# A change to a kernel

A Trainium2 kernel in raw Bass. Each change is traced through the code before it is run; then its result is given, and at the end why.

## The inputs

From the reference program:

~~~python
D_MODEL = 2048
BATCH = 1
SEQ = 256
DEPTH = 2
N_HEADS = 32
HEAD_DIM = 64
SWA_KV_HEADS = 4
SWA_WINDOW = 128
Q_BLOCK = 128
NSA_KV_HEADS = 4
CMP_LEN = 32
CMP_STRIDE = 16
CMP_HIDDEN = 512
SEL_LEN = 64
SEL_TOPK = 16
NSA_WINDOW = 512
D_FF = 5632
CONV_WIDTH = 3
RMS_EPS = 1e-6
MASK_VALUE = -1e30
FORCE_VALUE = 1e30
N_MIXERS = 2
N_SWA_LAYERS = (DEPTH + 1) // 2
N_NSA_LAYERS = DEPTH // 2
SWA_IN = N_HEADS * HEAD_DIM + 2 * SWA_KV_HEADS * HEAD_DIM
NSA_IN = N_HEADS * HEAD_DIM + 6 * NSA_KV_HEADS * HEAD_DIM + 3 * N_HEADS
F32 = jnp.float32
kernel_name = 'hybrid_swa_sink_nsa_convffn'
_drawn_inputs = setup_inputs
def setup_inputs(seed: int = 0) -> dict:
    key = jax.random.key(seed)
    ks = iter(jax.random.split(key, 32))
    def rnd(shape, scale):
        return jax.random.normal(next(ks), shape, jnp.float32) * scale
    HD = N_HEADS * HEAD_DIM
    return {
        'x': rnd((BATCH, SEQ, D_MODEL), 1.0),
        'norm_g': 1.0 + rnd((DEPTH, 4, D_MODEL), 0.02),
        'swa_w_in': rnd((N_SWA_LAYERS, D_MODEL, SWA_IN), D_MODEL ** -0.5),
        'swa_b_in': rnd((N_SWA_LAYERS, SWA_IN), 0.02),
        'swa_sinks': rnd((N_SWA_LAYERS, N_HEADS), 0.5),
        'swa_w_o': rnd((N_SWA_LAYERS, HD, D_MODEL), HD ** -0.5),
        'swa_b_o': rnd((N_SWA_LAYERS, D_MODEL), 0.02),
        'nsa_w_in': rnd((N_NSA_LAYERS, D_MODEL, NSA_IN), D_MODEL ** -0.5),
        'nsa_cmp_pe': rnd((N_NSA_LAYERS, 2, CMP_LEN, HEAD_DIM), 0.1),
        'nsa_cmp_w1': rnd((N_NSA_LAYERS, 2, CMP_LEN * HEAD_DIM, CMP_HIDDEN), (CMP_LEN * HEAD_DIM) ** -0.5),
        'nsa_cmp_b1': rnd((N_NSA_LAYERS, 2, CMP_HIDDEN), 0.02),
        'nsa_cmp_w2': rnd((N_NSA_LAYERS, 2, CMP_HIDDEN, HEAD_DIM), CMP_HIDDEN ** -0.5),
        'nsa_cmp_b2': rnd((N_NSA_LAYERS, 2, HEAD_DIM), 0.02),
        'nsa_w_o': rnd((N_NSA_LAYERS, HD, D_MODEL), HD ** -0.5),
        'ffn_w_gate': rnd((DEPTH, D_MODEL, D_FF), D_MODEL ** -0.5),
        'ffn_w_up': rnd((DEPTH, D_MODEL, D_FF), D_MODEL ** -0.5),
        'ffn_conv_w': rnd((DEPTH, CONV_WIDTH, D_FF), CONV_WIDTH ** -0.5),
        'ffn_conv_b': rnd((DEPTH, D_FF), 0.02),
        'ffn_w_down': rnd((DEPTH, D_FF, D_MODEL), D_FF ** -0.5),
    }
def setup_inputs(seed=0):
    import zlib
    import numpy as np
    out = dict(_drawn_inputs(seed))
    spreads = {}
    factors = {'nsa_cmp_b1': 6.862, 'nsa_cmp_b2': 4.131, 'ffn_conv_b': 3.557}
    for name, (base, spread) in spreads.items():
        noise = np.random.default_rng([zlib.crc32(name.encode()), seed]).standard_normal(out[name].shape)
        drawn = base * np.exp(spread * noise) if base else spread * noise
        out[name] = jnp.asarray(drawn.astype(out[name].dtype))
    for name, factor in factors.items():
        out[name] = (out[name] * factor).astype(out[name].dtype)
    return out
~~~

## The kernel

This version passes the check below. Parts that the changes do not touch are left out, as marked.

~~~python
from contextlib import ExitStack
import numpy as np
import concourse.bass as bass
from concourse import mybir
F32 = mybir.dt.float32
F32R = mybir.dt.float32r
ALU = mybir.AluOpType
ACT = mybir.ActivationFunctionType
P = 128
S = 256
D = 2048
F = 5632
HD = 64
NH = 32
GROUPS = 4
HPG = NH // GROUPS
KT = D // P
FT = F // P
UNIT = 512
UT = UNIT // P
NF = F // UNIT
CK = 2
CW = CK * UNIT
RING = 4
CH = KT // CK
# ... lines 26 to 31 left out
FAR = 1e30
NO_KEY = 1e20
CAUSAL = S // 2 * 3
TT = S // P
NP = 16
KV0, Q0, O0, FF0, DN0 = 0, 1, 5, 9, 31
KC1, KS1, KW1, WK1, WV1, Q1, O1, FF1, DN1 = 35, 36, 37, 38, 39, 40, 44, 48, 70
UNITS = 74
MIXED = [(KS1, c) for c in range(4)] + [(u, c + d) for c in range(4) for u, d in ((KS1, 4), (WK1, 0))]
# ... lines 41 to 49 stand in the diff
FIRST_PRODUCTS = (9, 2, 3)
OUT_PARTS = [(0, 2), (2, 4), (4, 6), (6, 7), (7, 8)]
# ... lines 52 to 67 left out
def attention_items(layer):
    if layer == 0:
        return [(i, "swa") for i in range(HPG)]
    return [(0, "cmp")] + [(2 * p + h, k) for p in range(HPG // 2) for k in ("sel", "win") for h in range(2)]
def attention_pairs(layer):
# ... lines 73 to 92 stand in the diff
            return c.enter_context(nc.sbuf_tensor(name, [P] + shape if isinstance(shape, list) else shape, dt))
# ... lines 94 to 100 stand in the diff
        raw = sb("raw", [RING, CW])
# ... lines 102 to 108 stand in the diff
        diag = sb("diag", [TT, P])
        rnorm = sb("rnorm", [S])
        g_sb = sb("g_sb", [8, KT])
# ... lines 112 to 146 left out
        with ExitStack() as c:
            with ExitStack() as c2:
                xT = sb("xT", [KT, S], F32, c2)
            with ExitStack() as c2:
                os_ = sb("os", [KT, 2 * S], F32R, c2)
# ... lines 152 to 156 left out
            with ExitStack() as c2:
                qg = sb("qg", [UT, S], F32, c2)
# ... lines 159 to 166 left out
            with ExitStack() as c2:
                scored = sb("scored", [2, 2, CAUSAL], F32, c2)
            sb("hold_kv", [8 * S], F32, c)
            k_dup = sb("k_dup", [2, GROUPS, S], F32, c)
# ... lines 171 to 175 left out
            own_head = sb("own_head", [HPG], F32, c)
            gates = sb("gates", [TT, 96], F32, c)
            dist = sb("dist", [CAUSAL], F32, c)
# ... lines 179 to 189 stand in the diff
            total = sb("total", [2, 2, TT], F32, c)
            recip = sb("recip", [2, 2, TT], F32, c)
# ... lines 192 to 205 left out
        half_ready, evacuated = sem("half_ready"), sem("evacuated")
# ... lines 207 to 211 left out
        q_scaled = sem("q_scaled")
# ... lines 213 to 218 left out
        r_spread, rnorm_ready = sem("r_spread"), sem("rnorm_ready")
# ... lines 220 to 222 left out
        scores_ready, scores_read, exp_ready = sem("scores_ready"), sem("scores_read"), sem("exp_ready")
        total_ready, recip_ready, probs_ready = sem("total_ready"), sem("recip_ready"), sem("probs_ready")
        probs_turned, turned_copied = sem("probs_turned"), sem("turned_copied")
        o_ready, o_hi_ready, o_read = sem("o_ready"), sem("o_hi_ready"), sem("o_read")
# ... lines 227 to 242 left out
        def items_before(layer, g=0):
            return (0 if layer == 0 else GROUPS * HPG) + g * len(attention_items(layer))
# ... lines 245 to 250 left out
        def group_pair(layer, m):
            return divmod(m, len(attention_pairs(layer)))
        def pair_heads(layer, m):
            return attention_pairs(layer)[group_pair(layer, m)[1]]
        def pair_item(layer, m):
            return attention_items(layer)[pair_heads(layer, m)[0]]
# ... lines 257 to 259 left out
        def items_through(layer, m):
            return item(layer, m, -1) + 1
        def scaled_item(layer, m, h):
            g, n = group_pair(layer, m)
            return item(layer, m, h) if layer == 0 else item(layer, m, h) - (g + 1)
# ... lines 265 to 271 left out
        PAIRS = [GROUPS * len(attention_pairs(layer)) for layer in range(2)]
# ... lines 273 to 334 left out
        def _(pool):
# ... lines 336 to 359 left out
            def bias_tables(layer):
# ... lines 361 to 364 left out
                for i in range(HPG):
                    slope = float(np.exp2(np.float32(-8.0 * (i + 1) / NH)))
                    step(nc.gpsimd.tensor_scalar(bias[:, i, :], dist[:], slope, 1.0, ALU.mult, ALU.mult))
                    causal(bias[:, i, :], layer == 0).then_inc(bias_ready, 1)
                if layer == 1:
# ... lines 370 to 385 left out
                    nc.gpsimd.affine_select(out=own_head[:], in_=own_head[:], compare_op=ALU.is_ge, fill=0.0,
                                            base=NP - 1, pattern=[[NP, HPG]], channel_multiplier=-1).then_inc(cmp_made, 1)
                    pool.wait_ge(cmp_made, 1)
            def mask_values(g):
                if g > 0:
                    last_sel = g * len(attention_pairs(1)) - 2
                    pool.wait_ge(o_ready, items_through(1, last_sel))
# ... lines 393 to 396 left out
            for layer in range(2):
                if layer == 1:
                    pool.wait_ge(chunk_used, first_chunk(KC1))
                    nc.gpsimd.memset(blocks[0][:, :, :, GROUPS * NC:HD].bitcast(F32), 0.0).then_inc(pads_ready, 1)
                    nc.gpsimd.memset(blocks[1][:, :, :, GROUPS * NC:HD].bitcast(F32), 0.0).then_inc(pads_ready, 1)
                bias_tables(layer)
                if layer == 1:
                    pool.wait_ge(gates_ready, 1)
                    pool.wait_ge(vc_rep_ready, 1)
# ... lines 406 to 422 stand in the diff
                                c = 3 * HPG * g + 3 * i + {"sel": 1, "win": 2}[kind]
                                ins = nc.gpsimd.tensor_scalar(e, e, r, gates[:, t, c:c + 1], ALU.mult, ALU.mult)
                        ins.then_inc(probs_ready, 1)
                def next_bias(m):
# ... lines 427 to 429 left out
                    for h, s in enumerate(pair_heads(layer, m)):
                        i, kind = attention_items(layer)[s]
                        if kind == "sel":
                            continue
                        pool.wait_ge(scores_read, item(layer, m, h) + 1)
                        pool.sem_inc(passed_pool, 1)
                        t = bias_c[:].rearrange("p a b n -> p (a b n)") if kind == "cmp" else bias[:, i, :]
                        nc.gpsimd.tensor_scalar(t, t, 0.25, 1.0, ALU.mult, ALU.mult).then_inc(bias_ready, 1)
# ... lines 438 to 444 stand in the diff
                nc.gpsimd.tensor_copy(cw[:].rearrange("p a b -> p (a b)"), conv_sb[:, layer, 0, :]).then_inc(cw_ready, 1)
# ... lines 446 to 450 left out
        def _(pe):
            mm = nc.tensor.matmul
            def chunk(c, last_c, g, slot, u, rhs, width, kt0, at, tile_before=None, spread=0):
                w = width
                for j in range(CK):
                    first, final = c == 0 and j == 0, c == last_c and j == CK - 1
                    r = rhs(kt0 + j)
                    def high(t):
                        cols = slice(j * UNIT + t * P, j * UNIT + (t + 1) * P)
                        return mm(sets[set_of(u)][:, t, 0:2 * w], whi[:, slot, cols], r, start=first, stop=final)
                    def low(t):
                        cols = slice(j * UNIT + t * P, j * UNIT + (t + 1) * P)
                        return mm(sets[set_of(u)][:, t, w:2 * w], wlo[:, slot, cols], r[:, 0:w], start=False, stop=False)
                    for t in range(UT + 1):
                        if t < UT:
                            if tile_before and t % CK == 0:
                                tile_before(c * UT + j * CK + t // CK)
                            if c == 0 and j == 0 and at is not None:
                                pe.wait_ge(evacuated, at + t)
                            if c == 0 and j == 0 and t == UT - 1 and spread:
                                pe.wait_ge(rnorm_ready, spread + 1)
                            if j == 0 and t == 0:
                                pe.wait_ge(lo_ready, g + 1)
                        if final:
                            if t < UT:
                                low(t)
                            if t > 0:
                                last = high(t - 1)
                        else:
                            if t < UT:
                                high(t)
                            if t > 0:
                                last = low(t - 1)
                last.then_inc(chunk_used, 1)
            def unit(u, source, lp=None, width=S, waits=None, tile_before=None, after_chunk=None, spread=0):
# ... lines 486 to 488 left out
                at = None if v is None else more_e + (UT * v + 1)
# ... lines 490 to 497 left out
            def token_chunk(u, k, source, c, g, tile_before=None):
                n = CHF if source is hid else CH
                for j in range(CK):
                    kt = CK * c + j
                    cols = slice(j * UNIT, (j + 1) * UNIT)
                    first, final = c == 0 and j == 0, c == n - 1 and j == CK - 1
                    turns = [(t, i) for t in range(TT) for i in range(3)] if final else \
                        [(t, i) for i in range(3) for t in range(TT)]
                    for m, (t, i) in enumerate(turns):
# ... lines 507 to 513 stand in the diff
                        w = wlo if i == 1 else whi
                        ins = mm(sets[0][:, CK * (k % 2) + t, :], source[:, kt, part], w[:, g % RING, cols],
                                 start=first and i == 0, stop=final and i == 2)
# ... lines 517 to 519 left out
            def token_unit(u, k, source, waits=None):
                for c in range(CHF if source is hid else CH):
                    if waits:
                        waits(c)
# ... lines 524 to 529 stand in the diff
            def turn_x(n, c):
# ... lines 531 to 584 left out
            def q_chunk(u, c, g, banks, tile_before=None):
                slot = g % RING
# ... lines 587 to 593 stand in the diff
                    for n, (t, i) in enumerate(turns):
# ... lines 595 to 606 stand in the diff
                        w = (wlo if i == 2 else whi)[:, slot, cols]
                        ins = mm(sets[0][:, banks[t // 2], (t % 2) * S:(t % 2 + 1) * S], w, r[:, S:2 * S] if i == 1 else r[:, 0:S],
                                 start=kt == 0 and i == 0 and t % 2 == 0, stop=kt == KT - 1 and i == 2 and t % 2 == 1)
                        if kt == KT - 1 and (t, i) == (1, 2) and u not in (KS1, KW1):
# ... lines 611 to 618 stand in the diff
                        waits(c)
                    q_chunk(u, c, first_chunk(u) + c, q_banks(u), tile_before)
                    if after_chunk:
                        after_chunk(c)
# ... lines 623 to 638 stand in the diff
                                ins = mm(b[:, t * P + p * 2 * NP:t * P + (p + 1) * 2 * NP], qg[:, p, t * P:(t + 1) * P],
                                         kc_all[:, g * 2 * NP:(g + 1) * 2 * NP], start=True, stop=True)
                        ins.then_inc(scores_ready, 1)
                        return
                    if kind == "swa":
                        pe.wait_ge(evacuated, UT * (q0 + g) + i // 2 + 1)
# ... lines 645 to 653 stand in the diff
                    if s >= 1:
                        pe.wait_ge(turned_copied, s)
                    if pair_item(layer, m)[1] == "cmp":
                        pe.wait_ge(cmp_probs, group_pair(layer, m)[0] + 1)
                        for t in range(TT):
                            ins = nc.tensor.transpose(ps_turned[:, t * P:(t + 1) * P],
# ... lines 660 to 676 stand in the diff
                            pe.wait_ge(v_staged, g + 1)
                        ins = mm(ps_o[:, 0:S], vc_g[:, p].rearrange("p b d -> p (b d)"), turned_c[:],
                                 start=True, stop=False)
                    if kind == "cmp":
# ... lines 681 to 700 stand in the diff
                    for f in range(2):
                        ins = nc.tensor.transpose(sets[1][:, b, tt * S + f * P:tt * S + (f + 1) * P],
                                                  v_raw[:, which, f, tt * P:(tt + 1) * P], ident[:])
                ins.then_inc(v_turned, 1)
            def compress_chunk(u, c, g):
                n = u - WK1
                if c == 0:
                    pe.wait_ge(block_ready, n + 1)
                    pe.wait_ge(pads_ready, n + 1)
                    pe.wait_ge(evacuated, UT * (KC1 + 1))
                pe.wait_ge(lo_ready, g + 1)
                for j in range(CK):
                    kt = CK * c + j
                    both = blocks[n][:, kt].rearrange("p a b -> p (a b)")
                    cols = slice(j * UNIT, (j + 1) * UNIT)
# ... lines 716 to 725 left out
            def gate_products(c):
                o = sets[1][0:96, 1, :]
                if c == 0:
                    pe.wait_ge(wg_ready, 1)
                    pe.wait_ge(evacuated, UT * (KC1 + 1))
# ... lines 731 to 852 left out
        def _(act):
# ... lines 854 to 959 left out
            def y_evac(u, n, k):
                biased = O0 <= u < O0 + 4
                def evac():
                    for t in range(TT):
                        act.wait_ge(y_first if t == 0 else chunk_used, 4 * n + k + 1 if t == 0 else end_of(u))
                        src = sets[0][:, CK * (k % 2) + t, :]
                        if biased:
                            act.wait_ge(evacuated, UT * u + CK * (t + 1))
# ... lines 968 to 972 left out
                        dst = unread[:, t, :].rearrange("p (a f) -> p a f", a=CK) if biased else unread[:, t, :]
# ... lines 974 to 990 stand in the diff
                    if kind == "cmp":
                        act.wait_ge(cmp_step, g * 6 + 3)
# ... lines 993 to 1022 stand in the diff
                for tile in range(CH * UT):
# ... lines 1024 to 1039 left out
            for layer in range(2):
# ... lines 1041 to 1043 left out
                else:
                    prenorm(2, 4, KC1)
                    def kc_evac():
                        act.dma_start(wg_raw[:], w_gates).then_inc(late_in, 16)
                        act.dma_start(w2k_sb[:, :, 0:HD], w2[:, 0]).then_inc(late_in, 16)
                        act.dma_start(w2k_sb[:, :, HD:P], w2[:, 0]).then_inc(late_in, 16)
# ... lines 1050 to 1052 left out
                def block_high(n):
                    act.wait_ge(block_built, n + 1)
                    A(blocks[n][:, :, 0, 0:GROUPS * NC], block_f[:], ACT.Copy).then_inc(block_hi, 1)
                def gate_weights_high():
                    act.wait_ge(late_in, 64)
                    A(wg_split[:, :, 0, :], wg_raw[:], ACT.Copy).then_inc(wg_hi, 1)
# ... lines 1059 to 1184 left out
        def _(dve):
# ... lines 1186 to 1311 left out
            def norms(n, u_last, gain, u=None):
# ... lines 1313 to 1317 left out
                def last_y():
# ... lines 1319 to 1321 left out
                    else:
                        dve.wait_ge(evacuated, UT * (u_last + 1))
# ... lines 1324 to 1354 left out
            def spread_to_rnorm(n):
                dve.wait_ge(r_spread, n + 1)
                if n == 0:
                    V.tensor_copy(post_rows[0:5 * KT, :], norm_banks[0][0:5 * KT, UT - 1, S:S + P]).then_inc(rows_turned, 1)
                V.tensor_copy(rnorm[:], norm_banks[n][:, UT - 1, 0:S]).then_inc(rnorm_ready, 1)
                dve.wait_ge(rnorm_ready, n + 1)
            def times_r(u, t, k):
                dve.wait_ge(evacuated, UT * (u + 1))
# ... lines 1363 to 1380 stand in the diff
                        dve.wait_ge(cmp_step, g * 6 + 1)
                        V.tensor_scalar(low_c[:], low_c[:], NO_KEY, None, ALU.min).then_inc(cmp_step, 1)
                        dve.wait_ge(cmp_step, g * 6 + 2)
                        V.tensor_tensor(probs_c[:], probs_c[:], low_c[:].unsqueeze(3).to_broadcast([P, TT, HPG, NP]),
                                        ALU.subtract).then_inc(cmp_step, 1)
                        return
                    dve.sem_inc(passed_dve, 1)
                    ends = (0, P, CAUSAL)
# ... lines 1389 to 1402 stand in the diff
                        dve.wait_ge(cmp_step, g * 6 + 4)
                        V.tensor_scalar(sum_c[:], sum_c[:], 1e-30, None, ALU.max).then_inc(cmp_step, 1)
                        dve.wait_ge(cmp_step, g * 6 + 5)
                        V.reciprocal(sum_c[:], sum_c[:]).then_inc(recip_ready, 1)
                        dve.wait_ge(recip_ready, items_through(layer, m))
                        gates_c = gates[:].rearrange("p t (h k) -> p t h k", k=3)[:, :, g * HPG:(g + 1) * HPG, 0]
                        V.tensor_tensor(sum_c[:], sum_c[:], gates_c, ALU.mult).then_inc(cmp_step, 1)
                        dve.wait_ge(cmp_step, g * 6 + 6)
# ... lines 1411 to 1420 stand in the diff
                        tot = total
# ... lines 1422 to 1446 stand in the diff
                for tile in range(CH * UT):
# ... lines 1448 to 1469 left out
            def build_blocks(n):
                for j in range(GROUPS):
                    hp = (j % 2) * HD
# ... lines 1473 to 1478 left out
            for layer in range(2):
# ... lines 1480 to 1497 left out
                def read_kv(n):
                    dve.wait_ge(chunk_used, used_up((KS1, KW1)[n]))
                    for k, t in enumerate((k_raw, v_raw)):
                        V.tensor_tensor(t[:, n], sets[0][:, 2 * n + k, :].rearrange("p (f s) -> p f s", f=2), row_of_r(2),
                                        ALU.mult).then_inc(evacuated, 2)
                    dve.wait_ge(evacuated, UT * ((KS1, KW1)[n] + 1))
                    dve.sem_inc(summed, 1)
                def sum_gates():
                    dve.wait_ge(gate_half, 1)
                    V.tensor_tensor(gate_t[0:96, :], gate_t[0:96, :], sets[1][0:96, 1, S:2 * S], ALU.add).then_inc(gate_summed, 1)
# ... lines 1508 to 1514 left out
                def q_evac(u):
                    g = u - q0
                    for half_unit in range(2):
                        if half_unit == 0:
# ... lines 1519 to 1525 stand in the diff
                def mixed_splits():
                    for n in range(RING, len(MIXED) + RING):
# ... lines 1528 to 1543 left out
                        if n == freed_by(KW1):
                            read_kv(1)
                            dve.sem_inc(evacuated, 2 * UT)
# ... lines 1547 to 1622 left out
    for layer in range(2):
# ... lines 1624 to 1658 left out
~~~

## The check

Each version is built for the chip and then run in the instruction-level simulator with its race detector on. The run must end, and the outputs must be finite and agree with the reference within bounds. A version can fail by a data race, a semaphore race, a deadlock, NaN or inf, wrong values, a read of memory that it has not written, or a refusal by the build. The simulator fills memory that was never written with NaN and refuses most reads of bytes that still belong to an earlier tile. The race detector takes semaphore waits and drains, with what follows from them, as order. Queue order serves between TensorE's matmuls and transposes, except in the row-tile case below; on another engine it does not order a compute instruction's write after an earlier compute instruction's read, whatever the distance. It also counts as data races, when nothing orders them, two engines on one PSUM bank and 32-partition quadrant, reads included; two matmuls from different row tiles of one tiling mode into one bank and quadrant; and two Pool instructions in which different Q7 cores both read or both write the same 16 partitions, the cores being counted from each operand's start partition. A wait on an engine's compute instruction covers its earlier compute instructions. Most reads of SBUF or PSUM bytes last written under another tensor's name are refused, padding included.

## Change 1, to the kernel above

~~~diff
--- before.py
+++ after.py
@@ -41,9 +41,9 @@
 MIXED += [(u, c + d) for c in range(4) for u, d in ((KW1, 0), (WK1, 4))]
 MIXED += [v for c in range(4) for v in ((KW1, c + 4), (WV1, 2 * c), (WV1, 2 * c + 1))]
 MIXED += [(Q1, c) for c in range(8)]
-LAG = 2
 TURNED_SUMS = 3
-FIRST_SLOT = 3
+BLOCKS = (8, 16)
+COMPRESSED = -1
 LAST_SLOT = 47
 PAIR_ORDER = [(0, c) for c in range(6)] + [(1, c) for c in range(6)] + [(0, 6), (0, 7), (1, 6), (1, 7)]
 IDLE_PRODUCTS = 11
@@ -73,20 +73,51 @@
     if layer == 0:
         return [(2 * n, 2 * n + 1) for n in range(HPG // 2)]
     return [(0,)] + [(2 * n + 1, 2 * n + 2) for n in range(HPG)]
+def block_slots(layer):
+    if layer == 0:
+        at = [CH * UT * g + o for g in range(GROUPS - 1) for o in (4, 18)]
+        scored, turned = [(0, 3, 6, 9)] * len(at), [(1, 4, 7, 10)] * len(at)
+        last = (3, 12)
+        scored, turned = scored + [(0, 2, 4, 6)] * 4, turned + [(1, 3, 5, 7)] * 4
+    else:
+        at = [CH * UT * g + o for g in range(GROUPS - 1) for o in (6, 13, 20, 26)]
+        scored, turned = [(0, 2, 3, 5)] * len(at), [(1, 3, 4, 5)] * len(at)
+        last = (4, 9, 14, 19)
+        scored, turned = scored + [(0, 1, 3, 4)] * 4 + [(0, 2, 3, 5)] * 2, turned + [(1, 2, 3, 4)] * 4 + [(1, 3, 5, 7)] * 2
+    at += [CH * UT * (GROUPS - 1) + o for o in last + (26, 36)]
+    return at, scored, turned
 def attention_steps(layer):
-    per, slots = len(attention_pairs(layer)), CH * UT
-    last = (GROUPS - 1) * per
-    final = 2 * (per + LAG + 1) - 1
-    at = [[[] for _ in range(slots)] for _ in range(GROUPS - 1)] + [[[] for _ in range(LAST_SLOT + 1)]]
-    for k in range(2 * (GROUPS * per + LAG + 1)):
-        m, h = divmod(k, 2)
-        if m < last:
-            slot = FIRST_SLOT + k * slots // (2 * per)
-        else:
-            slot = (GROUPS - 1) * slots + FIRST_SLOT + (k - 2 * last) * (LAST_SLOT - FIRST_SLOT) // final
+    slots = CH * UT
+    at, scored, turned = block_slots(layer)
+    hosts = [[[] for _ in range(slots)] for _ in range(GROUPS - 1)] + [[[] for _ in range(LAST_SLOT + 1)]]
+    scoring = hosts
+    turning = [[[] for _ in h] for h in hosts]
+    def put(where, slot, what):
         host = min(slot // slots, GROUPS - 1)
-        at[host][slot - host * slots].append((m, h))
-    return at
+        where[host][slot - host * slots].append(what)
+    for b in range(BLOCKS[layer] + 2):
+        first_of_group = layer == 1 and b % 4 == 0 and b < BLOCKS[layer]
+        if first_of_group:
+            put(scoring, at[b] - (3 if b // 4 < GROUPS - 1 else 2), (b, COMPRESSED))
+        if layer == 1 and b % 4 == 1 and b < BLOCKS[layer]:
+            put(turning, at[b], (b - 1, COMPRESSED))
+        for k in range(4):
+            put(scoring, at[b] + scored[b][k], (b, k))
+            if 1 <= b <= BLOCKS[layer]:
+                put(turning, at[b] + turned[b][k], (b - 1, k))
+    return scoring, turning
+def block_pairs(layer, b):
+    if layer == 0:
+        return (2 * b, 2 * b + 1)
+    first = (2 * HPG // 2 + 1) * (b // 4) + 1 + 2 * (b % 4)
+    return (first, first + 1)
+def compressed_pair(b):
+    return (2 * HPG // 2 + 1) * (b // 4)
+def block_of(layer, m):
+    if layer == 0:
+        return divmod(m, 2)
+    g, r = divmod(m, 2 * HPG // 2 + 1)
+    return 4 * g + (r - 1) // 2, (r - 1) % 2
 def build_program(nc, x, gains, stream, b_in, b_o, sinks, conv, pe, b1, w2, b2k, b2v, w_gates, out):
     with ExitStack() as ctx:
         def sb(name, shape, dt=F32, c=ctx):
@@ -94,7 +125,7 @@
         def sem(name):
             return ctx.enter_context(nc.semaphore(name))
         sets = [ctx.enter_context(nc.psum_tensor(f"set{i}", [P, UT, 512], F32)) for i in range(2)]
-        ps_scores = [sets[1][:, 0, :], sets[1][:, 1, :]]
+        ps_scores = [[sets[1][:, 0, :], sets[1][:, 1, :]], [sets[0][:, 2, :], sets[0][:, 3, :]]]
         ps_turned = sets[1][:, 2, :]
         ps_o = sets[1][:, 3, :]
         norm_banks = [sets[0], sets[1], sets[0], sets[1], sets[1]]
@@ -102,7 +133,11 @@
         whi = sb("whi", [RING, CW], F32R)
         wlo = sb("wlo", [RING, CW], F32R)
         x_sb = sb("x_sb", [CH, TT, FC])
-        half = sb("half", [2, UT, S])
+        with ExitStack() as c:
+            half = sb("half", [2, UT, S], F32, c)
+        with ExitStack() as c:
+            turned = sb("turned", [2, 2, CAUSAL], F32, c)
+        sb("hold_half", [2 * UT * S])
         ones = sb("ones", [P])
         ident = sb("ident", [P])
         fold = sb("fold", [HD])
@@ -179,11 +214,10 @@
             bias = sb("bias", [HPG, CAUSAL], F32, c)
             bias_c = sb("bias_c", [TT, HPG, NP], F32, c)
             with ExitStack() as c2:
-                probs = sb("probs", [LAG, 2, CAUSAL], F32, c2)
-                turned = sb("turned", [2, 2, CAUSAL], F32, c2)
+                probs = sb("probs", [2, 2, 2, CAUSAL], F32, c2)
             with ExitStack() as c2:
                 wg_raw = sb("wg_raw", [KT, 96], F32, c2)
-            sb("hold_s", [(4 + 2 * LAG) * CAUSAL], F32, c)
+            sb("hold_s", [8 * CAUSAL], F32, c)
             neg_max = sb("neg_max", [2, 2, TT], F32, c)
             sums = sb("sums", [2, 2, TT], F32, c)
             sink_e = sb("sink_e", [2, 2, TT], F32, c)
@@ -406,17 +440,18 @@
                     mask_values(0)
                 def normalize(m):
                     i, kind = pair_item(layer, m)
-                    g, n = group_pair(layer, m)
+                    g = group_pair(layer, m)[0]
                     if kind == "cmp":
                         return
+                    b, n = block_of(layer, m)
                     pool.wait_ge(recip_ready, items_through(layer, m))
                     pool.sem_inc(passed_pool, 1)
                     ends = (0, P, CAUSAL)
                     for h, s in enumerate(pair_heads(layer, m)):
                         i, kind = attention_items(layer)[s]
                         for t in range(TT):
-                            e = probs[:, m % LAG, h, ends[t]:ends[t + 1]]
-                            r = recip[:, m % 2, h, t:t + 1]
+                            e = probs[:, b % 2, n, h, ends[t]:ends[t + 1]]
+                            r = recip[:, n, h, t:t + 1]
                             if kind == "swa":
                                 ins = nc.gpsimd.tensor_scalar(e, e, r, 1.0, ALU.mult, ALU.mult)
                             else:
@@ -438,7 +473,7 @@
                 for m in range(PAIRS[layer]):
                     normalize(m)
                     next_bias(m)
-                    if pair_item(layer, m)[1] == "cmp" and m > 0:
+                    if layer == 1 and m > HPG and group_pair(layer, m)[1] == 2:
                         mask_values(group_pair(layer, m)[0])
                 ff = FF0 if layer == 0 else FF1
                 pool.wait_ge(chunk_used, first_chunk(ff))
@@ -507,7 +542,7 @@
                         if tile_before and m % 3 == 0:
                             tile_before(j * CK + m // 3)
                         if first and i == 0:
-                            pe.wait_ge(evacuated, UT * (u - 1))
+                            pe.wait_ge(evacuated, UT * (u if u in (O0, O1) else u - 1))
                         if j == 0 and m == 0:
                             pe.wait_ge(lo_ready, g + 1)
                         part = slice(S * (i == 2) + t * P, S * (i == 2) + (t + 1) * P)
@@ -524,6 +559,8 @@
                     token_chunk(u, k, source, c, first_chunk(u) + c)
             def output_pair(u, waits, before):
                 for n, (k, c) in enumerate(PAIR_ORDER):
+                    if (k, c) == (1, 0):
+                        pe.wait_ge(scores_read, items_through(0 if u == O0 else 1, PAIRS[0 if u == O0 else 1] - 1))
                     waits(c)
                     token_chunk(u + k, k, os_, c, first_chunk(u) + n,
                                 (lambda tile, n=n: before(n * UT + tile)) if n * UT <= LAST_SLOT else None)
@@ -587,7 +624,7 @@
                 for j in range(CK):
                     kt = CK * c + j
                     r = hs[:, kt, :]
-                    if kt == KT - 1:
+                    if kt == KT - 1 or kt == 0 and u not in (KS1, KW1):
                         turns = [(t, i) for t in range(UT) for i in range(3)]
                     else:
                         turns = [(t + a, i) for t in (0, 1) for i in range(3) for a in (0, 2)]
@@ -595,12 +632,15 @@
                         if tile_before and n % 6 == 0:
                             tile_before(c * UT + j * CK + n // 6)
                         if kt == 0 and n == 0:
-                            if u in (Q0 + 1, KW1):
-                                pe.wait_ge(rnorm_ready, 1 if u < KW1 else 3)
-                            if u in (Q1, Q1 + 1):
-                                pe.wait_ge(evacuated, UT * ((KS1 if u == Q1 else KW1) + 1))
-                            elif u in (Q0 + 2, Q0 + 3, Q1 + 2, Q1 + 3):
-                                pe.wait_ge(evacuated, UT * (u - 1))
+                            if u == KW1:
+                                pe.wait_ge(rnorm_ready, 3)
+                            if u == Q1:
+                                pe.wait_ge(evacuated, UT * (KS1 + 1))
+                        if kt == 0 and n in (0, 6):
+                            if Q0 < u < O0:
+                                pe.wait_ge(q_scaled, UT * (u - Q0 - 1) + (2 if n == 0 else 4))
+                            if Q1 < u < O1:
+                                pe.wait_ge(evacuated, UT * (u - 1) + (2 if n == 0 else 4))
                         if j == 0 and n == 0:
                             pe.wait_ge(lo_ready, g + 1)
                         cols = slice(j * UNIT + t * P, j * UNIT + (t + 1) * P)
@@ -611,8 +651,7 @@
                             ins.then_inc(q_first, 1)
                 ins.then_inc(chunk_used, 1)
             def q_banks(u):
-                second = u == KW1 or (u - (Q0 if u < O0 else Q1)) % 2 == 1 and u != KS1
-                return [2, 3] if second else [0, 1]
+                return [2, 3] if u == KW1 else [0, 1]
             def q_unit(u, waits=None, tile_before=None, after_chunk=None):
                 for c in range(CH):
                     if waits:
@@ -623,16 +662,16 @@
             def attention(layer, host):
                 items = attention_items(layer)
                 q0 = (Q0, Q1)[layer]
-                at = attention_steps(layer)[host]
-                def scores(m):
+                scoring, turning = [steps[host] for steps in attention_steps(layer)]
+                def scores(m, n):
                     i, kind = pair_item(layer, m)
                     g = group_pair(layer, m)[0]
-                    if m >= 1:
+                    if m >= 1 and n == 0:
                         pe.wait_ge(scores_read, item(layer, m, 0))
                     if m == 0:
                         pe.wait_ge(k_dup_ready, 1 if layer == 0 else 5)
                     if kind == "cmp":
-                        b = ps_scores[0]
+                        b = ps_scores[0][0]
                         for p in range(HPG // 2):
                             pe.wait_ge(evacuated, UT * (q0 + g) + p + 1)
                             for t in range(TT):
@@ -645,9 +684,9 @@
                     which = 1 if kind == "win" else 0
                     heads = [slice(h * HD, (h + 1) * HD) for h in range(2)]
                     for h, hp in enumerate(heads):
-                        mm(ps_scores[h][:, P:CAUSAL], qg[hp, i // 2, P:S], k_dup[hp, which, g, :], start=True, stop=True)
+                        mm(ps_scores[n][h][:, P:CAUSAL], qg[hp, i // 2, P:S], k_dup[hp, which, g, :], start=True, stop=True)
                     for h, hp in enumerate(heads):
-                        mm(ps_scores[h][:, 0:P], qg[hp, i // 2, 0:P], k_dup[hp, which, g, 0:P], start=True,
+                        mm(ps_scores[n][h][:, 0:P], qg[hp, i // 2, 0:P], k_dup[hp, which, g, 0:P], start=True,
                            stop=True).then_inc(scores_ready, 1)
                 def turn(m, h):
                     s = item(layer, m, h)
@@ -660,17 +699,18 @@
                                                       probs_c[:, t].rearrange("p a n -> p (a n)"), ident[:])
                     else:
                         pe.wait_ge(probs_ready, scaled_item(layer, m, h) + 1)
-                        e = probs[:, m % LAG, h, :]
+                        b, n = block_of(layer, m)
+                        e = probs[:, b % 2, n, h, :]
                         for t in range(3):
                             ins = nc.tensor.transpose(ps_turned[:, t * P:(t + 1) * P], e[:, t * P:(t + 1) * P], ident[:])
                     ins.then_inc(probs_turned, 1)
-                def outputs(m):
+                def outputs(m, n):
                     i, kind = pair_item(layer, m)
                     g = group_pair(layer, m)[0]
                     p = i // 2
                     pe.wait_ge(turned_copied, items_through(layer, m))
                     starts = kind == "cmp" or kind == "sel" and p > 0
-                    if starts or kind == "swa":
+                    if starts or kind == "swa" and n == 0:
                         pe.wait_ge(o_read, 16 * layer + 4 * g + p)
                     if starts:
                         if kind == "cmp":
@@ -681,20 +721,30 @@
                         ins.then_inc(o_ready, 1)
                         return
                     v = v_nat[:, 1 if kind == "win" else 0, :, g * HD:(g + 1) * HD]
+                    at = S * n if kind == "swa" else 0
                     for h in range(2):
-                        mm(ps_o[h * HD:(h + 1) * HD, 0:S], v[:, 0, :], turned[:, m % 2, h, 0:S], start=kind == "swa",
+                        mm(ps_o[h * HD:(h + 1) * HD, at:at + S], v[:, 0, :], turned[:, n, h, 0:S], start=kind == "swa",
                            stop=False)
                     for h in range(2):
-                        mm(ps_o[h * HD:(h + 1) * HD, P:S], v[:, 1, :], turned[:, m % 2, h, S:CAUSAL], start=False,
+                        mm(ps_o[h * HD:(h + 1) * HD, at + P:at + S], v[:, 1, :], turned[:, n, h, S:CAUSAL], start=False,
                            stop=kind != "sel").then_inc(o_ready, 1)
                 def before(tile):
-                    for m, h in at[tile]:
-                        if LAG <= m < PAIRS[layer] + LAG and h < len(pair_heads(layer, m - LAG)):
-                            turn(m - LAG, h)
-                        if h == 0 and m < PAIRS[layer]:
-                            scores(m)
-                        if h == 0 and LAG + 1 <= m:
-                            outputs(m - LAG - 1)
+                    for b, k in scoring[tile]:
+                        if k == COMPRESSED:
+                            scores(compressed_pair(b), 0)
+                        if k == 0 and b < BLOCKS[layer]:
+                            for n, m in enumerate(block_pairs(layer, b)):
+                                scores(m, n)
+                        if k == 0 and b >= 2:
+                            if layer == 1 and (b - 2) % 4 == 0:
+                                outputs(compressed_pair(b - 2), 0)
+                            for n, m in enumerate(block_pairs(layer, b - 2)):
+                                outputs(m, n)
+                    for b, k in turning[tile]:
+                        if k == COMPRESSED:
+                            turn(compressed_pair(b), 0)
+                        else:
+                            turn(block_pairs(layer, b)[k // 2], k % 2)
                 return before
             def turn_values(which, b):
                 for tt in range(TT):
@@ -974,17 +1024,18 @@
                         A(dst, src, ACT.Square, accum_out=sq_y[:, t, k:k + 1]).then_inc(y_squared, 1)
                 return evac
             def attention(layer, host):
-                at = attention_steps(layer)[host]
+                scoring, turning = [steps[host] for steps in attention_steps(layer)]
                 def copy_turned(m, h):
                     act.wait_ge(probs_turned, item(layer, m, h) + 1)
                     if pair_item(layer, m)[1] == "cmp":
                         if m > 0:
-                            act.wait_ge(o_ready, items_through(layer, m - 2))
+                            act.wait_ge(o_ready, items_through(layer, m - 1))
                         A(turned_c[:], ps_turned[:, 0:S], ACT.Copy).then_inc(turned_copied, 1)
                         return
-                    if m >= 2:
-                        act.wait_ge(o_ready, items_through(layer, m - 2))
-                    A(turned[:, m % 2, h, :], ps_turned[:, 0:CAUSAL], ACT.Copy).then_inc(turned_copied, 1)
+                    b, n = block_of(layer, m)
+                    if b > 0:
+                        act.wait_ge(o_ready, items_through(layer, block_pairs(layer, b - 1)[1]))
+                    A(turned[:, n, h, :], ps_turned[:, 0:CAUSAL], ACT.Copy).then_inc(turned_copied, 1)
                 def exponents(m, h):
                     g, n = group_pair(layer, m)
                     i, kind = attention_items(layer)[attention_pairs(layer)[n][h]]
@@ -993,30 +1044,40 @@
                         A(probs_c[:], probs_c[:], ACT.Exp, scale=-1.0).then_inc(exp_ready, 1)
                         return
                     act.wait_ge(scores_read, item(layer, m, h) + 1)
-                    b = m % 2
+                    at, b = block_of(layer, m)
                     ends = (0, P, CAUSAL)
                     for t in range(TT):
                         cols = slice(ends[t], ends[t + 1])
-                        ins = A(probs[:, m % LAG, h, cols], scored[:, b, h, cols], ACT.Exp, bias=neg_max[:, b, h, t:t + 1],
+                        ins = A(probs[:, at % 2, b, h, cols], scored[:, b, h, cols], ACT.Exp, bias=neg_max[:, b, h, t:t + 1],
                                 scale=-1.0, accum_out=sums[:, b, h, t:t + 1])
                     if kind == "swa":
                         ins = A(sink_e[:, b, h, :], neg_max[:, b, h, :], ACT.Exp,
                                 bias=sinks_sb[:, g * HPG + i:g * HPG + i + 1])
                     ins.then_inc(exp_ready, 1)
-                def pair_high(m):
+                def pair_high(m, n):
                     g = group_pair(layer, m)[0]
                     p = pair_item(layer, m)[0] // 2
-                    act.wait_ge(o_ready, items_through(layer, m))
-                    A(os_[:, g * 4 + p, 0:S], ps_o[:, 0:S], ACT.Copy).then_inc(o_hi_ready, 1)
+                    at = S * n if layer == 0 else 0
+                    A(os_[:, g * 4 + p, 0:S], ps_o[:, at:at + S], ACT.Copy).then_inc(o_hi_ready, 1)
                 def step(tile):
-                    for m, h in at[tile]:
-                        o = m - LAG - 1
-                        if h == 1 and o >= 0 and pair_item(layer, o)[1] in ("swa", "win"):
-                            pair_high(o)
-                        if LAG <= m < PAIRS[layer] + LAG and h < len(pair_heads(layer, m - LAG)):
-                            copy_turned(m - LAG, h)
-                        if m < PAIRS[layer] and h < len(pair_heads(layer, m)):
-                            exponents(m, h)
+                    for b, k in turning[tile]:
+                        if k == COMPRESSED:
+                            copy_turned(compressed_pair(b), 0)
+                        else:
+                            copy_turned(block_pairs(layer, b)[k // 2], k % 2)
+                    for b, k in scoring[tile]:
+                        if k == COMPRESSED:
+                            continue
+                        if k == 0 and b < BLOCKS[layer] and layer == 1 and b % 4 == 0:
+                            exponents(compressed_pair(b), 0)
+                        if b < BLOCKS[layer]:
+                            exponents(block_pairs(layer, b)[k // 2], k % 2)
+                        if k == 1 and b >= 2:
+                            pairs = block_pairs(layer, b - 2)
+                            act.wait_ge(o_ready, items_through(layer, pairs[1]))
+                            for n, m in enumerate(pairs):
+                                if pair_item(layer, m)[1] != "sel":
+                                    pair_high(m, n)
                 return step
             def attention_unit(u, evac, step):
                 g0 = first_chunk(u)
@@ -1363,18 +1424,18 @@
                 V.tensor_tensor(t, t, row_of_r(t.shape[1]), ALU.mult).then_inc(summed, 1)
                 dve.wait_ge(summed, k)
             def attention(layer, host):
-                at = attention_steps(layer)[host]
+                scoring = attention_steps(layer)[0][host]
                 def add_bias(m, h):
                     g, n = group_pair(layer, m)
                     i, kind = attention_items(layer)[attention_pairs(layer)[n][h]]
-                    b = m % 2
+                    b = 0 if kind == "cmp" else block_of(layer, m)[1]
                     dve.wait_ge(scores_ready, item(layer, m, h) + 1)
                     dve.wait_ge(bias_ready, bias_made(layer, g, i, kind))
                     if kind == "cmp":
                         if g > 0:
                             dve.wait_ge(probs_turned, items_before(layer, g - 1) + 1)
                         flat = probs_c[:].rearrange("p a b n -> p (a b n)")
-                        V.tensor_tensor(flat, ps_scores[0][:, 0:TT * HPG * NP], bias_c[:].rearrange("p a b n -> p (a b n)"),
+                        V.tensor_tensor(flat, ps_scores[0][0][:, 0:TT * HPG * NP], bias_c[:].rearrange("p a b n -> p (a b n)"),
                                         ALU.add).then_inc(scores_read, 1)
                         dve.wait_ge(scores_read, item(layer, m, h) + 1)
                         V.tensor_reduce(low_c[:], probs_c[:], mybir.AxisListType.X, ALU.min).then_inc(cmp_step, 1)
@@ -1389,14 +1450,13 @@
                     for t in range(TT):
                         cols = slice(ends[t], ends[t + 1])
                         ins = V.tensor_tensor_reduce(
-                            out=scored[:, b, h, cols], in0=ps_scores[h][:, cols], in1=bias[:, i, cols], scale=1.0,
+                            out=scored[:, b, h, cols], in0=ps_scores[b][h][:, cols], in1=bias[:, i, cols], scale=1.0,
                             scalar=neg_sinks[:, g * HPG + i:g * HPG + i + 1] if kind == "swa" else NO_KEY,
                             op0=ALU.add, op1=ALU.min, accum_out=neg_max[:, b, h, t:t + 1])
                     ins.then_inc(scores_read, 1)
                 def reciprocals(m):
                     g = group_pair(layer, m)[0]
                     i, kind = pair_item(layer, m)
-                    b = m % 2
                     dve.wait_ge(exp_ready, items_through(layer, m))
                     if kind == "cmp":
                         V.tensor_reduce(sum_c[:], probs_c[:], mybir.AxisListType.X, ALU.add).then_inc(cmp_step, 1)
@@ -1411,10 +1471,9 @@
                         V.tensor_tensor(probs_c[:], probs_c[:], sum_c[:].unsqueeze(3).to_broadcast([P, TT, HPG, NP]),
                                         ALU.mult).then_inc(cmp_probs, 1)
                         return
-                    if m >= 2 and pair_item(layer, m - 2)[1] != "cmp":
-                        dve.wait_ge(probs_ready, scaled_item(layer, m - 2, -1) + 1)
-                    elif m >= 3:
-                        dve.wait_ge(probs_ready, scaled_item(layer, m - 3, -1) + 1)
+                    at, b = block_of(layer, m)
+                    if at > 0:
+                        dve.wait_ge(probs_ready, scaled_item(layer, block_pairs(layer, at - 1)[b], -1) + 1)
                     tot = sums
                     if kind == "swa":
                         V.tensor_tensor(total[:, b], sums[:, b], sink_e[:, b], ALU.add).then_inc(total_ready, 2)
@@ -1422,25 +1481,31 @@
                         dve.wait_ge(total_ready, g * HPG + (i + 2))
                     V.reciprocal(recip[:, b].rearrange("p a b -> p (a b)"),
                                  tot[:, b].rearrange("p a b -> p (a b)")).then_inc(recip_ready, 2)
-                def pair_low(m):
+                def pair_low(m, n):
                     g = group_pair(layer, m)[0]
                     p = pair_item(layer, m)[0] // 2
+                    at = S * n if layer == 0 else 0
                     dve.wait_ge(o_hi_ready, 16 * layer + 4 * g + (p + 1))
                     at_pair = os_[:, g * 4 + p, :]
-                    V.tensor_tensor(at_pair[:, S:2 * S], ps_o[:, 0:S], at_pair[:, 0:S].bitcast(F32),
+                    V.tensor_tensor(at_pair[:, S:2 * S], ps_o[:, at:at + S], at_pair[:, 0:S].bitcast(F32),
                                     ALU.subtract).then_inc(o_read, 1)
                 def step(tile):
-                    for m, h in at[tile]:
-                        if h == 0:
-                            if 1 <= m < PAIRS[layer] + 1:
-                                reciprocals(m - 1)
-                            if m < PAIRS[layer]:
-                                for k in range(len(pair_heads(layer, m))):
-                                    add_bias(m, k)
+                    for b, k in scoring[tile]:
+                        if k == COMPRESSED:
+                            add_bias(compressed_pair(b), 0)
                             continue
-                        o = m - LAG - 1
-                        if o >= 0 and pair_item(layer, o)[1] in ("swa", "win"):
-                            pair_low(o)
+                        if k == 0 and 1 <= b <= BLOCKS[layer]:
+                            reciprocals(block_pairs(layer, b - 1)[1])
+                        if k == 1 and layer == 1 and b % 4 == 0 and b < BLOCKS[layer]:
+                            reciprocals(compressed_pair(b))
+                        if b < BLOCKS[layer]:
+                            if k == 2:
+                                reciprocals(block_pairs(layer, b)[0])
+                            add_bias(block_pairs(layer, b)[k // 2], k % 2)
+                        if k == 2 and b >= 2:
+                            for n, m in enumerate(block_pairs(layer, b - 2)):
+                                if pair_item(layer, m)[1] != "sel":
+                                    pair_low(m, n)
                 return step
             def attention_unit(u, evac, step):
                 g0 = first_chunk(u)
@@ -1519,7 +1584,9 @@
                             dve.wait_ge(q_first, GROUPS * layer + g + 1)
                         else:
                             dve.wait_ge(chunk_used, first_chunk(u) + CH)
-                        bank = sets[0][:, 2 * (g % 2) + half_unit, :]
+                        if g > 0:
+                            dve.wait_ge(scores_ready, items_before(layer, g))
+                        bank = sets[0][:, half_unit, :]
                         V.scalar_tensor_tensor(qg[:, 2 * half_unit:2 * half_unit + 2, :],
                                                bank.rearrange("p (t s) -> p t s", t=2), -HD ** -0.5, row_of_r(2),
                                                ALU.mult, ALU.mult).then_inc(evacuated if layer == 1 else q_scaled, 2)
~~~

### Trace

**Step 1: the hunks in order.**
- Constants: `LAG` and `FIRST_SLOT` go, `BLOCKS` and `COMPRESSED` come in.
- `block_slots`, `attention_steps`, `block_pairs` and `block_of` give a schedule of two-pair blocks.
- `ps_scores` gains set 0 banks 2 and 3.
- `turned` moves onto the bytes of `half`. `probs` becomes [2,2,2,384].
- Pool: new `probs` and `recip` indices, and `mask_values` is called later.
- PE token units: new `evacuated` and `scores_read` waits.
- `q_chunk`: new turn order and waits, with Q units always on banks 0 and 1.
- PE `scores`, `turn`, `outputs`: block slots, and `ps_o` halves for layer 0.
- ACT and DVE follow the blocks. `q_evac` gains a `scores_ready` wait.

**Step 2: space.** Old `probs` plus `turned` was 4·384 + 4·384 elements. New `probs` is 8·384, equal to `hold_s`. `hold_half` is 2048 elements and `turned` needs 1536. SBUF does not grow.

**Step 3: slots.** Layer 0 has 6+2+2 = 10 entries in `at` against 6+4 in `scored`. Layer 1 has 12+4+2 = 18 against 12+6.
- Layer 1 group 0 starts at 6, 13, 20, 26. Its last score step is 31 and its last turn 31. The compressed item of block 4 is at 38−3 = 35.
- Block 12 is at 100, its compressed item at 98, after block 11's last step at 95.
- Block 15 is at 115 and ends at 119, which is local slot 23. The flush entries are at local 26 and 36. The last step is 41, below `LAST_SLOT`.

Item order is therefore kept: previous block, compressed item, next block.

**Step 4: can the score banks be overwritten early?** `scores(m, 0)` waits `scores_read` for every earlier item. `scores(m, 1)` writes set 0 banks 2 and 3, whose last reader is the previous block's pair 1, and the preceding wait covers it. Q units use banks 0 and 1 and O units with k=0 also 0 and 1. (1,0) is n=6, slot 24, after the last scores at 19, and it waits for all `scores_read`. DVE's final `add_bias` at 23 needs only scores already issued. `output_pair` requires a `before`, which suits the hosting pair O0 or O1; its callers are left out.

**Step 5: earlier users of banks 2 and 3.** The `rnorm_ready` wait of Q0+1 is gone. The first pair-1 scores follow a wait on `evacuated` of Q0, whose scaling on DVE uses the `rnorm` that was read out of bank 3. In layer 1 the Q1 evacuation count lies above `UT * (KW1 + 1)`, so `read_kv(1)` is complete.

**Step 6: Q banks.** With kt=0 the turns run t=0, 1 for n=0..5 (bank 0) and t=2, 3 from n=6 (bank 1). For Q0+1 the waits are `q_scaled` 2 and 4; for Q1+1 they are `evacuated` 162 and 164, the first and second half of Q1. The start at t=0 clears the bank's bits, then t=1 overwrites its own columns, as the Trainium skill's PSUM page describes. Could the earlier wait deadlock? The old schedule already needed the evacuated unit at slot 3, inside chunk 0 of the next unit, so DVE reaches `q_evac` without that chunk being used. Closed.

**Step 7: `qg` reuse.** The new `scores_ready` wait is 8g in layer 0. All group scores are issued by local slot 18 (layer 0) or 26 (layer 1), before the unit ends. No cycle.

**Step 8: `scored`, `probs`, `sums`, `recip`.** DVE runs `reciprocals` of the previous pair 1 before the new block's first `add_bias`, and that waits `exp_ready` for the whole previous block. This frees `scored` and `neg_max`. ACT's exponent waits `scores_read`, issued after those reciprocals, so `sums` is free. `probs[b % 2]` was used by block b−2; ACT passed its `probs_turned` waits in `copy_turned`, for example by slot 11 before block 1's slot 13. `recip[:, n]` waits `probs_ready` of block b−1's pair n, and Pool's preceding `recip_ready` wait also orders the old `total` read.

**Step 9: `turned`.** `outputs` of block b−1 stands at `at[b+1]`, and `copy_turned` of block b at `at[b+1]+1` or later, waiting that `o_ready`. For the compressed item at `at[b]`, PE issues the old outputs before the turn. Every read is of bytes ACT wrote under the name `turned`. Is `half` live? Its users are left out; the hosting Q and O matmul code printed does not name it. Later writers come after ACT's final `o_ready` wait.

**Step 10: Pool.** `mask_values(g)` runs at m = 11, 20, 29. For m=11 it waits for group 0's last sel output, issued at block 5's start. By then Pool has normalized both pairs of block 4, and the old block 3 outputs need nothing later from Pool. `v_staged` is needed only at block 6. No cycle.

**Step 11: `ps_o`.** In layer 0 pair 0 uses columns 0:256 and pair 1 256:512. Pair 0 has finished accumulating before pair 1's start clears the bits, so data survive. The n=0 `o_read` wait is 4g+p, exactly both pairs of the preceding block. ACT waits for both pairs' outputs before reading.

**Step 12: do ACT and DVE meet on the `ps_o` bank?** ACT issues `pair_high` for both pairs at k=1. DVE's first `pair_low` waits only `4 * g + (p + 1)`, the first copy. That wait alone does not exclude ACT's second read of the same bank, and the PSUM page counts read against read as a collision. DVE runs it at k=2, however, two or three tiles later. For block 6 these are slots 101 and 103, inside one weight chunk; for block 8, 124 and 126. If the weight split hands each tile from ACT to DVE, DVE's wait for a tile between them orders ACT's second copy. If it hands over per chunk, blocks 6 and 8 are exposed. The lines of `attention_unit`, and of ACT's and DVE's `output_pair`, that decide this are left out; only the loop over `CH * UT` tiles of `attention_unit` is visible. Layer 1 copies one pair per block, so the question does not arise there.

**Step 13: compressed item.** `exponents` runs at k=0, its reciprocal at k=1 and its turn at the next block's start. `cmp_step` still advances in groups of six. `probs_c` waits for the previous group's turn.

**Step 14: weighing.** Counts, buffers and slots close. The riskiest access is layer 0's first `pair_low` beside ACT's second `pair_high`. The tile gap and the per-tile loops make a handover in between likely, though no printed line proves it. The forecast is a pass, with a PSUM bank race as the main alternative.

Verdict before the run: it passes the check (chance of passing: 66 in 100).

### Result

The version failed with a data race.

~~~text
PsumBankConflict: PSUM bank conflict (core 0): DVE READ(set1) and the earlier Activation READ(set1) both use PSUM bank 7, partitions 0-31, and nothing orders them: the earlier instruction is Activation instruction #107 and engine DVE is only synchronized with Activation instructions through #106.
Prior Instruction I-9646 : ACT Activation out=[dt.float32r@os_set+512:[[8192, 128], [1, 256]]] in=[dt.float32@set1_set+1792:[[2048, 128], [1, 256]], 0, 1, 0] func=ActivationFunctionType.Copy  update:S[o_hi_ready]++1
Current Instruction I-12173 : DVE TensorTensor wait:S[o_hi_ready]>=1 out=[dt.float32r@os_set+256:[[8192, 128], [1, 256]]] in=[dt.float32@set1_set+1536:[[2048, 128], [1, 256]], dt.float32@os_set:[[8192, 128], [1, 256]]] op=AluOpType.subtract  update:S[o_read]++1
~~~

## Trying a fix

Step 12 named this pair. `I-9646` is ACT's second copy, at 1792 = 1536 + `S`; `I-12173` is DVE's first subtraction at 1536, waiting `o_hi_ready` >= 1. That covers ACT only through #106. The first `pair_low` of a layer 0 block has to wait for both copies.

~~~diff
--- before.py
+++ after.py
@@ -1486,5 +1486,5 @@
                     p = pair_item(layer, m)[0] // 2
                     at = S * n if layer == 0 else 0
-                    dve.wait_ge(o_hi_ready, 16 * layer + 4 * g + (p + 1))
+                    dve.wait_ge(o_hi_ready, 16 * layer + 4 * g + (p + 2 - n if layer == 0 else p + 1))
                     at_pair = os_[:, g * 4 + p, :]
                     V.tensor_tensor(at_pair[:, S:2 * S], ps_o[:, at:at + S], at_pair[:, 0:S].bitcast(F32),
~~~

In layer 0, p is even for n = 0 and odd for n = 1, so both waits become the count after the block's second copy. ACT issues both copies after one `o_ready` wait and needs no `pair_low` of that block between them, so no cycle arises. The next block's copies follow `o_read`. Layer 1 keeps its count. The remaining risk is a fault hidden behind this one, chiefly in the left-out users of `half` and `q_scaled`. Chance of passing: 73 in 100.

The patched version passed the check.

The run confirms that the longer wait removes the reported conflict and that no second fault lay behind it; the patched version was not run on a chip. It cures the fault. Layer 0's first `pair_low` gives up only the overlap with ACT's second copy, which the bank forbids. Layer 1's count is unchanged, since it copies one pair per block. The forecast's worry about users of `half` and `q_scaled` rested on left-out lines.

## Why change 1 failed

The deciding rule is the check's: two engines on one PSUM bank and 32-partition quadrant race unless ordered, reads included, whichever columns they touch. The passing kernel had one pair in `ps_o`, so its one-copy wait covered the only ACT read. On a chip, reads that overlap raise `PSUM_COLLISION` and mostly return wrong data, by the Trainium skill's PSUM page (not run).

The trace in hindsight. The trace's forecast of a pass was wrong. Step 12 found the exact pair of accesses and noted that the wait "alone does not exclude ACT's second read". It then let a distance of two or three tiles stand in for an order.

It assumed that a handover at a tile or chunk would supply the missing edge, and that only two places would be exposed under a handover per chunk. Block 0 refutes this. Its outputs are flushed by entry 2 at slot 36, with the copies at 39 and the subtraction at 42. Those are local slots 7 and 10, in different weight chunks, yet the message finds no order.

The printed waits in between on other engines' work could have been listed: `scores_ready`, `bias_ready`, `probs_ready` and `exp_ready`. The first three count PE and Pool work that does not wait for these copies. ACT's step issues `exponents(block_pairs(layer, b)[k // 2], k % 2)` before the `pair_high` loop, so `exp_ready` does not reach the second copy either.

Step 12 also mislabels its slots: 101/103 and 124/126 belong to entries 6 and 8, which flush blocks 4 and 6.

Step 8's example is wrong too, though its conclusion holds. The turns placed at `at[b]` are those of block b−1, so in layer 1 block 0 is turned at slots 14 to 18, before block 2's slot 20 reuses its `probs`, and nothing is turned by slot 11.

To carry over. When a change places two results in one PSUM bank and two engines read them, check that every access by one engine is ordered, one way or the other, against every access by the other engine to the same bank and quadrant. A wait for the copy of the same columns is not enough. Tile distance in the schedule is no such order.
